# A change to a kernel

A Trainium2 kernel in raw Bass. Each change is traced through the code before it is run; then its result is given, and at the end why.

## The inputs

From the reference program:

~~~python
D_MODEL = 1024
BATCH = 1
SEQ = 1024
DEPTH = 1
DEC_BATCH = 8
DEC_SEQ = 16
PAST_LEN = 128
CHUNK = 64
Q_BLOCK = 128
HEAD_DIM = 64
SB_HEADS = 8
FOX_HEADS = 8
SB_WIDTH = SB_HEADS * HEAD_DIM
FOX_WIDTH = FOX_HEADS * HEAD_DIM
IN_WIDTH = 3 * SB_WIDTH + 3 * FOX_WIDTH + FOX_HEADS
N_GROUPS = 4
EXPERTS_PER_GROUP = 4
N_EXPERTS = N_GROUPS * EXPERTS_PER_GROUP
TOP_K = 2
EXPERT_HIDDEN = 256
N_MOD = 6
RMS_EPS = 1e-6
kernel_name = 'stickbreak_fox_hmoe_stream_step'
_drawn_inputs = setup_inputs
def setup_inputs(seed: int = 0) -> dict:
    key = jax.random.key(seed)
    ks = jax.random.split(key, 32)
    f32 = jnp.float32
    def nrm(k, shape, scale):
        return jax.random.normal(k, shape, f32) * scale
    d = D_MODEL
    return {
        'x_prompt': nrm(ks[0], (BATCH, SEQ, d), 1.0),
        'x_sample': nrm(ks[1], (DEC_BATCH, DEC_SEQ, d), 1.0),
        'cache_sb_k': nrm(ks[2], (DEPTH, DEC_BATCH, SB_HEADS, PAST_LEN, HEAD_DIM), 1.0),
        'cache_sb_v': nrm(ks[3], (DEPTH, DEC_BATCH, SB_HEADS, PAST_LEN, HEAD_DIM), 1.0),
        'cache_fox_k': nrm(ks[4], (DEPTH, DEC_BATCH, FOX_HEADS, PAST_LEN, HEAD_DIM), 1.0),
        'cache_fox_v': nrm(ks[5], (DEPTH, DEC_BATCH, FOX_HEADS, PAST_LEN, HEAD_DIM), 1.0),
        'cache_fox_logf': jax.nn.log_sigmoid(2.0 + nrm(ks[6], (DEPTH, DEC_BATCH, FOX_HEADS, PAST_LEN), 1.0)),
        'c_prompt': nrm(ks[7], (BATCH, d), 1.0),
        'c_sample': nrm(ks[8], (DEC_BATCH, d), 1.0),
        'w_ada': nrm(ks[9], (DEPTH, d, N_MOD * d), d ** -0.5),
        'b_ada': nrm(ks[10], (DEPTH, N_MOD * d), 0.01),
        'g_mix': 1.0 + nrm(ks[11], (DEPTH, d), 0.02),
        'w_in': nrm(ks[12], (DEPTH, d, IN_WIDTH), d ** -0.5),
        'b_f': 2.0 + nrm(ks[13], (DEPTH, FOX_HEADS), 0.1),
        'w_ba': nrm(ks[14], (DEPTH, SB_WIDTH, d), SB_WIDTH ** -0.5),
        'w_bb': nrm(ks[15], (DEPTH, FOX_WIDTH, d), FOX_WIDTH ** -0.5),
        'w_gate': nrm(ks[16], (DEPTH, d, 2 * d), d ** -0.5),
        'b_gate': nrm(ks[17], (DEPTH, 2 * d), 0.01),
        'w_out': nrm(ks[18], (DEPTH, d, d), d ** -0.5),
        'g_moe': 1.0 + nrm(ks[19], (DEPTH, d), 0.02),
        'w_rg': nrm(ks[20], (DEPTH, d, N_GROUPS), d ** -0.5),
        'b_rg': nrm(ks[21], (DEPTH, N_GROUPS), 0.01),
        'w_re': nrm(ks[22], (DEPTH, d, N_EXPERTS), d ** -0.5),
        'b_re': nrm(ks[23], (DEPTH, N_EXPERTS), 0.01),
        'w1': nrm(ks[24], (DEPTH, N_EXPERTS, d, EXPERT_HIDDEN), d ** -0.5),
        'w3': nrm(ks[25], (DEPTH, N_EXPERTS, d, EXPERT_HIDDEN), d ** -0.5),
        'w2': nrm(ks[26], (DEPTH, N_EXPERTS, EXPERT_HIDDEN, d), EXPERT_HIDDEN ** -0.5),
        'g_final': 1.0 + nrm(ks[27], (d,), 0.02),
    }
def setup_inputs(seed=0):
    import zlib
    import numpy as np
    out = dict(_drawn_inputs(seed))
    spreads = {}
    factors = {'b_gate': 22.662,
     'b_rg': 55.438,
     'b_re': 60.634,
     'g_final': 30.141,
     'g_mix': 2.779,
     'cache_fox_logf': 2.843,
     'g_moe': 3.749}
    for name, (base, spread) in spreads.items():
        noise = np.random.default_rng([zlib.crc32(name.encode()), seed]).standard_normal(out[name].shape)
        drawn = base * np.exp(spread * noise) if base else spread * noise
        out[name] = __import__('jax').numpy.asarray(drawn.astype(out[name].dtype))
    for name, factor in factors.items():
        out[name] = (out[name] * factor).astype(out[name].dtype)
    return out
~~~

## The kernel

This version passes the check below. Parts that the changes do not touch are left out, as marked.

~~~python
import concourse.bass as bass
from concourse import mybir
from contextlib import ExitStack
F32 = mybir.dt.float32
F32R = mybir.dt.float32r
BF16 = mybir.dt.bfloat16
I32 = mybir.dt.int32
ACT = mybir.ActivationFunctionType
ALU = mybir.AluOpType
AX = mybir.AxisListType.X
P = 128
D = 1024
KD = D // P
SEQ = 1024
NB, NQ, PAST = 8, 16, 128
T = SEQ + NB * NQ
TT = T // P
CH = 384
NC = T // CH
HD, H = 64, 8
PAIRS = H // 2
PASTS = NB * PAST
SB_Q, SB_K, SB_V = 0, 512, 1024
FX_Q, FX_K, FX_V, FX_F = 1536, 2048, 2560, 3072
NG, EG, NE, EH = 4, 4, 16, 256
# ... lines 26 to 31 left out
    def __init__(self, sem, base=0):
        self.sem, self.base, self.n = sem, base, 0
# ... lines 34 to 41 left out
def program(nc, x_prompt, x_sample, cache_sb_k, cache_sb_v, cache_fox_k, cache_fox_v, cache_fox_logf,
            c_prompt, c_sample, w_ada, b_ada, g_mix, w_in, b_f, w_ba, w_bb, w_gate, b_gate, w_out,
            g_moe, w_rg, b_rg, w_re, b_re, w1, w3, w2, g_final,
# ... lines 45 to 51 stand in the diff
    h2_d = scratch("h2_d", (T, D))
    slot_d = scratch("slot_d", (SLOTS, 1), I32)
    moe_d = scratch("moe_d", (SLOTS, D))
    top = ExitStack()
    def holder(ctx, stage):
        taken = []
        def give_back():
            nc.clear_and_free_semaphores(taken)
            nc.all_engine_barrier()
        def sem(name):
            taken.append(nc.alloc_semaphore(f"{stage}_{name}"))
            return taken[-1]
        if stage != "all":
            ctx.callback(give_back)
        sb = lambda name, shape, dt=F32: ctx.enter_context(nc.sbuf_tensor(f"{stage}_{name}", shape, dt))
        return sb, sem
    def cols(k, t):
        return slice(t * P, (t + 1) * P)
    with top:
        sb, sem = holder(top, "all")
        ident = sb("ident", [P, P])
# ... lines 73 to 77 left out
        G = top.enter_context(nc.psum_tensor("G", [P, 6, 512], F32))
        TB = top.enter_context(nc.psum_tensor("TB", [P, 2, 512], F32))
        def stage_start(xT):
            ctx = ExitStack()
            with ctx:
# ... lines 83 to 99 left out
                def _(sp):
# ... lines 101 to 106 left out
                    for t in range(TT):
                        if t >= 3:
                            sp.wait_ge(x_turned, t - 2)
                        src = x_prompt[0, t * P:(t + 1) * P, :] if t < TT - 1 else x_sample.rearrange("b i n -> (b i) n")
# ... lines 111 to 120 left out
                def _(pool):
                    pool.memset(ident[:], 0.0).then_inc(consts, 1)
                    pool.memset(ones[:], 1.0).then_inc(consts, 1)
                    pool.memset(eps[:], EPS).then_inc(consts, 1)
                    pool.wait_ge(consts, 3)
                    pool.affine_select(out=ident[:], in_=ident[:], compare_op=ALU.not_equal, fill=1.0, base=0,
                                       pattern=[[-1, P]], channel_multiplier=1).then_inc(ident_ready, 1)
                    pool.wait_ge(ident_ready, 1)
                    pool.tensor_copy(identb[:], ident[:]).then_inc(ident_ready, 1)
                @block.scalar
                def _(act):
                    act.wait_ge(c_in, 32)
                    act.activation(csig[:], crow[:], ACT.Sigmoid).then_inc(c_sig, 1)
                    for t in range(TT):
                        act.wait_ge(x_turned, t + 1)
                        act.activation(xT[:, 0:4, t * P:(t + 1) * P],
                                       G[:, 3 * (t % 2), :].rearrange("p (k n) -> p k n", n=P), ACT.Copy).then_inc(x_act, 1)
# ... lines 138 to 205 left out
                    def _(sp):
                        sp.dma_start(xT_d, xT[:]).then_inc(xT_out, 16)
                        sp.wait_ge(xT_out, 16)
                @block.tensor
                def _(pe):
                    for c in range(NC):
                        for k in range(KD):
                            pe.wait_ge(sq_ready, c * KD + k + 1)
                            pe.matmul(G[:, c, 0:CH], ones[:], sq[k % 2][:], start=k == 0, stop=k == KD - 1).then_inc(sq_used, 1)
# ... lines 215 to 240 left out
                    def low(k):
                        dve.wait_ge(hi_ready, k + 1)
                        dve.tensor_tensor(hlo[:, k, :], dst(k), hhi[:, k, :].bitcast(F32), ALU.subtract).then_inc(lo_ready, 1)
# ... lines 244 to 257 left out
        def stage_forget(hhi, hlo):
            ctx = ExitStack()
            with ctx:
# ... lines 261 to 293 left out
                def _(pool):
                    pool.memset(wfhi[:].bitcast(F32), 0.0).then_inc(padded, 1)
                    pool.memset(wflo[:].bitcast(F32), 0.0).then_inc(padded, 1)
                    pool.memset(zero[:], 0.0).then_inc(padded, 1)
# ... lines 298 to 311 left out
                def _(pe):
                    pe.wait_ge(wf_lo, 1)
                    for c in range(NC):
                        for k in range(KD):
                            for n, (w, h) in enumerate(((wfhi, hhi), (wfhi, hlo), (wflo, hhi))):
                                m = pe.matmul(G[:, c, 0:CH], w[:, k, :], h[:, k, c * CH:(c + 1) * CH],
                                              start=k == 0 and n == 0, stop=k == KD - 1 and n == 2)
                    m.then_inc(fg_done, 1)
                @block.vector
                def _(dve):
# ... lines 322 to 331 left out
                    for b in range(NB):
                        lo, new = SEQ + b * PAST, SEQ + PASTS + b * NQ
# ... lines 334 to 339 left out
        def stage_attend(fox, hhi, hlo):
            ctx = ExitStack()
            QC, KC_, VC = (FX_Q, FX_K, FX_V) if fox else (SB_Q, SB_K, SB_V)
            cache_k, cache_v = (cache_fox_k[0], cache_fox_v[0]) if fox else (cache_sb_k[0], cache_sb_v[0])
            k_p, v_p, k_s, v_s = (fxk_p, fxv_p, fxk_s, fxv_s) if fox else (sbk_p, sbv_p, sbk_s, sbv_s)
            with ctx:
                sb, sem = holder(ctx, "fox" if fox else "sb")
                wraw = [sb(f"wraw{j}", [P, KD, P]) for j in range(2)]
                whi = [sb(f"whi{j}", [P, KD, P], F32R) for j in range(2)]
                wlo = [sb(f"wlo{j}", [P, KD, P], F32R) for j in range(2)]
                raw = [sb(f"raw{j}", [P, T]) for j in range(3)]
                qhi = [sb(f"qhi{h}", [P, T], F32R) for h in range(2)]
                qlo = [sb(f"qlo{h}", [P, T], F32R) for h in range(2)]
                ks = [sb(f"ks{h}", [P, T], F32R) for h in range(2)]
                kc = [sb(f"kc{h}", [P, PASTS], F32R) for h in range(2)]
                kcache = sb("kcache", [P, NB, P])
# ... lines 356 to 362 stand in the diff
                mnew = sb("mnew", [P, P], BF16)
                mpast = sb("mpast", [P, PASTS], BF16)
                if fox:
                    nfb = sb("nfb", [P, 2, SEQ + PASTS + P])
                    mx = sb("mx", [P, 2])
                    ssum = sb("ssum", [P, 2])
                else:
                    R = sb("R", [P, T])
                    SC = sb("SC", [P, T + 1])
                    zer = sb("zer", [P, 1])
                w_in_ = [sem(f"w_in{j}") for j in range(2)]
                kcache_in, vcache_in, nfb_in = sem("kcache_in"), sem("vcache_in"), sem("nfb_in")
                masks, w_hi, w_lo, proj_done, raw_ready = sem("masks"), sem("w_hi"), sem("w_lo"), sem("proj_done"), sem("raw_ready")
                q_hi, q_lo, k_hi, k_lo, kc_done, kc_hi, kc_lo = (sem("q_hi"), sem("q_lo"), sem("k_hi"), sem("k_lo"),
                                                                 sem("kc_done"), sem("kc_hi"), sem("kc_lo"))
                turned, t_dve, t_act = sem("turned"), sem("t_dve"), sem("t_act")
                z_ready, s_ready, r_ready, scanned, w_ready, pv_done, y_ready = (sem("z_ready"), sem("s_ready"), sem("r_ready"), sem("scanned"),
                                                                                 sem("w_ready"), sem("pv_done"), sem("y_ready"))
                max_ready, neg_ready, rinv_ready = sem("max_ready"), sem("neg_ready"), sem("rinv_ready")
                kv_out, y_out = sem("kv_out"), sem("y_out")
# ... lines 383 to 389 stand in the diff
                uses = [(nblocks(t) + 3) // 4 for h, t in items]
                before = [sum(uses[:n]) for n in range(NI + 1)]
                KV_USES = 6
# ... lines 393 to 400 stand in the diff
                    pool.memset(mnew[:], 0.0).then_inc(masks, 1)
                    pool.memset(mpast[:], 0.0).then_inc(masks, 1)
                    step = Count(masks, 3)
                    pool.wait_ge(masks, 3)
                    strict = 0 if fox else -1
# ... lines 406 to 413 left out
                                                                pattern=[[NQ, NB], [0, n]], channel_multiplier=-1))
                    if not fox:
                        step.inc(pool.memset(zer[:], 0.0))
# ... lines 417 to 438 stand in the diff
                            sp.dma_start(kcache[:, :, h * HD:(h + 1) * HD], kv[:, bass.ds(i * 2 + h, 1), :, :].rearrange("k a b d -> k (a b) d"))\
                              .then_inc(kcache_in, 16)
                            sp.dma_start(vcache[:, :, h * HD:(h + 1) * HD], vv[:, bass.ds(i * 2 + h, 1), :, :].rearrange("k a b d -> k (a b) d"))\
                              .then_inc(vcache_in, 16)
                        if fox:
# ... lines 444 to 449 stand in the diff
                                sp.dma_start(o_p[0, 0, bass.ds(i * 2 + h, 1)].rearrange("a (t p) d -> p (a t) d", p=P),
                                             tok[:, 0:TT - 1, h * HD:(h + 1) * HD]).then_inc(kv_out, 16)
# ... lines 452 to 472 stand in the diff
                                    for c in range(NC):
# ... lines 474 to 479 stand in the diff
                            elif u < KV_USES + 2:
                                pe.wait_ge(t_dve, i * KV_USES + (u - 1))
                            else:
                                pe.wait_ge(t_act, i * before[NI] + (u - KV_USES - 1))
# ... lines 484 to 491 left out
                        def scores(n):
                            h, t = items[n]
                            g = zgroup(n)
                            if n == 0:
                                pe.wait_ge(q_lo, i * 4 + 4)
                                pe.wait_ge(k_lo, i * 2 + 2)
                                pe.wait_ge(raw_ready, i * 3 + 3)
# ... lines 499 to 505 stand in the diff
                                parts[-1] = (parts[-1][0], mdiag[:])
                            else:
                                parts = [(kc[h][:, lo:lo + 512], mpast[:, lo:lo + 512]) for lo in (0, 512)]
                                parts.append((ks[h][:, SEQ:T], mnew[:]))
                            for b, (key, mask) in enumerate(parts):
# ... lines 511 to 516 left out
                            m.then_inc(z_ready, 1)
                        def turn_weights(n):
                            h, t = items[n]
                            pe.wait_ge(w_ready, i * NI + (n + 1))
                            for u in range(uses[n]):
# ... lines 522 to 546 stand in the diff
                            m = pe.transpose(G[:, 3 + b // 4, (b % 4) * P:(b % 4 + 1) * P], kcache[:, b, :], ident[:])
# ... lines 548 to 575 stand in the diff
                            if j == 1:
                                for h in range(2):
                                    a = slice(h * HD, (h + 1) * HD)
                                    act.activation(ks[h][a, :], raw[1][a, :], ACT.Copy).then_inc(k_hi, 1)
                        act.wait_ge(kc_done, i + 1)
                        for h in range(2):
                            a = slice(h * HD, (h + 1) * HD)
                            act.activation(kc[h][a, :].rearrange("p (c n) -> p c n", n=512), G[a, 3:5, :], ACT.Copy).then_inc(kc_hi, 1)
                        def weigh(n):
                            h, t = items[n]
                            src = G[:, zgroup(n):zgroup(n) + 3, :].rearrange("p c n -> p (c n)")[:, 0:keys(t)]
                            if not fox:
# ... lines 588 to 619 stand in the diff
                            for half in range(2):
                                dve.tensor_tensor(qlo[h][half * HD:(half + 1) * HD, :], raw[0][a, :], qhi[h][a, :].bitcast(F32),
                                                  ALU.subtract).then_inc(q_lo, 1)
                        dve.wait_ge(k_hi, i * 2 + 2)
                        for h in range(2):
                            a, o = slice(h * HD, (h + 1) * HD), slice((1 - h) * HD, (2 - h) * HD)
                            dve.tensor_tensor(ks[h][o, :], raw[1][a, :], ks[h][a, :].bitcast(F32), ALU.subtract).then_inc(k_lo, 1)
                        def take_kv(tok, u0):
                            if u0 == 0:
                                dve.wait_ge(kv_out, i * KV_OUT)
                            for u in range(3):
                                nb = min(4, TT - 4 * u)
                                dve.wait_ge(turned, i * TURNS + (u0 + u + 1))
                                dve.tensor_copy(tok[:, 4 * u:4 * u + nb, :].rearrange("p b n -> p (b n)"),
                                                TB[:, (u0 + u) % 2, 0:nb * P]).then_inc(t_dve, 1)
                        take_kv(ktok, 0)
                        dve.wait_ge(kc_hi, i * 2 + 2)
                        for h in range(2):
                            a, o = slice(h * HD, (h + 1) * HD), slice((1 - h) * HD, (2 - h) * HD)
                            dve.tensor_tensor(kc[h][o, :].rearrange("p (c n) -> p c n", n=512), G[a, 3:5, :],
                                              kc[h][a, :].bitcast(F32).rearrange("p (c n) -> p c n", n=512),
                                              ALU.subtract).then_inc(kc_lo, 1)
# ... lines 642 to 644 left out
                        dve.wait_ge(y_out, i * 16)
                        def weigh(n):
                            h, t = items[n]
                            w = keys(t)
# ... lines 649 to 723 stand in the diff
                sb, sem = holder(ctx, "merge")
                kn = (KD, 4, KD, 4)
                wraw = [sb(f"mraw{j}", [P, kn[j], P]) for j in range(4)]
                whi = [sb(f"mhi{j}", [P, kn[j], P], F32R) for j in range(4)]
                wlo = [sb(f"mlo{j}", [P, kn[j], P], F32R) for j in range(4)]
                sg = [sb(f"sg{j}", [P, T]) for j in range(2)]
                w_in_ = [sem(f"mw_in{j}") for j in range(4)]
                w_hi, w_lo, prod_done, sg_ready, m_ready, mix_ready, mix_out = (sem("mw_hi"), sem("mw_lo"), sem("prod_done"), sem("sg_ready"),
# ... lines 732 to 737 left out
                def _(sp):
                    with sp.Fori(0, KD) as i:
                        for j in range(4):
                            sp.wait_ge(w_lo, i * 4)
                            sp.dma_start(wraw[j][:], srcs[j][:, :, bass.ds(i * P, P)]).then_inc(w_in_[j], 16)
                        sp.wait_ge(mix_ready, i + 1)
                        sp.dma_start(mix_d[bass.ds(i, 1)].rearrange("a p n -> (a p) n"), sg[0][:]).then_inc(mix_out, 16)
                    sp.wait_ge(mix_out, 16 * KD)
                @block.tensor
                def _(pe):
                    with pe.Fori(0, KD) as i:
                        for j in range(4):
# ... lines 750 to 752 left out
                            hi, lo, k0 = (hhi, hlo, 0) if j % 2 == 0 else (yhi, ylo, 4 * (j // 2))
# ... lines 754 to 760 left out
                def _(act):
                    with act.Fori(0, KD) as i:
# ... lines 763 to 767 left out
                        for j in range(2):
# ... lines 769 to 771 left out
                            act.activation(sg[j][:].rearrange("p (c n) -> p c n", n=CH), G[:, 0:3, 0:CH], ACT.Sigmoid,
                                           bias=vecT[:, bass.ds(i + (64 + 8 * j), 1)]).then_inc(sg_ready, 1)
# ... lines 774 to 804 left out
                def _(sp):
                    for k in range(KD):
                        if k >= 2:
                            sp.wait_ge(m_lo, k - 1)
                        sp.dma_start(mraw[k % 2][:], mix_d[k]).then_inc(mix_in[k % 2], 16)
                    sp.dma_start(xT[:], xT_d).then_inc(xT_in, 16)
                    with sp.Fori(0, KD // 2) as i:
                        for j in range(2):
                            sp.wait_ge(w_lo, i * 2)
                            sp.dma_start(wraw[j][:], wv[:, :, bass.ds(i * 2 * P + j * P, P)]).then_inc(w_in_[j], 16)
# ... lines 815 to 828 left out
                def _(act):
                    for k in range(KD):
                        act.wait_ge(mix_in[k % 2], 16 * (k // 2 + 1))
                        act.activation(mhi[:, k, :], mraw[k % 2][:], ACT.Copy).then_inc(m_hi, 1)
                    with act.Fori(0, KD // 2) as i:
                        for j in range(2):
                            act.wait_ge(w_in_[j], i * 16 + 16)
                            act.wait_ge(prod_done, i * 2)
                            act.activation(whi[j][:], wraw[j][:], ACT.Copy).then_inc(w_hi, 1)
# ... lines 838 to 868 left out
                bias = sb("bias", [P, NG + NE])
# ... lines 870 to 957 left out
                def _(act):
                    for s_in, s_out, v in ((exp_in, exp_out, geq[:]), (exp2_in, exp2_out, m2[:])):
                        act.wait_ge(s_in, 1)
                        act.activation(v, v, ACT.Exp).then_inc(s_out, 1)
                    for n in range(len(jobs)):
                        take(act, n, 0, lambda o, i: act.activation(o, i, ACT.Copy), r_act)
# ... lines 964 to 1064 left out
                def _(sp):
                    sp.dma_start(tok[:], slot_d.rearrange("(p j) a -> p (j a)", p=P)).then_inc(tok_in, 16)
                    with sp.Fori(0, LOOPS) as i:
                        for j in range(2):
                            e = sp.value_load(tile_expert[0:1, bass.ds(i * 2 + j, 1)], min_val=0, max_val=NE - 1)
                            sp.wait_ge(u_lo, i * 2 + j if j else i * 2)
                            sp.dma_start(ur[j][:, :, 0:EH], w1v[:, bass.ds(e, 1)].rearrange("p a k n -> p (a k) n")).then_inc(u_in[j], 16)
                            sp.dma_start(ur[j][:, :, EH:2 * EH], w3v[:, bass.ds(e, 1)].rearrange("p a k n -> p (a k) n")).then_inc(u_in[j], 16)
                            sp.wait_ge(d_lo, i * 2 + j if j else i * 2)
                            sp.dma_start(dr[j][:], w2v[:, bass.ds(e, 1)].rearrange("p a k n -> p (a k) n")).then_inc(d_in[j], 16)
# ... lines 1075 to 1169 left out
        def stage_final(slots, weights):
            ctx = ExitStack()
            with ctx:
# ... lines 1173 to 1204 left out
                def _(pool):
                    for t in range(TT):
                        if t >= 2:
                            pool.wait_ge(x2_ready, t - 1)
                        for c, (y, s) in enumerate(((y0, y0_in), (y1, y1_in))):
                            pool.indirect_dma_start(y[t % 2][:], None, moe_d, bass.IndirectOffsetOnAxis(ap=slots[:, c * TT + t:c * TT + t + 1], axis=0))\
                                .then_inc(s[t % 2], 16)
                @block.tensor
                def _(pe):
                    for s in range(2):
                        pe.wait_ge(wide_ready, s + 1)
                        for k in range(KD):
                            m = pe.transpose(G[:, 3 * s + k // 4, (k % 4) * P:(k % 4 + 1) * P], wide[:, k, :], ident[:])
                        m.then_inc(g_turned, 1)
                @block.scalar
                def _(act):
                    for t in range(TT):
                        act.wait_ge(x2_ready, t + 1)
                        act.activation(sqd[:], x1[t % 2][:], ACT.Square, accum_out=ss[:, t:t + 1]).then_inc(ss_ready, 1)
                        act.wait_ge(ss_ready, 2 * t + 1)
                        act.activation(ss[:, t:t + 1], ss[:, t:t + 1], ACT.Sqrt, bias=eps[:, 0:1], scale=1.0 / D).then_inc(ss_ready, 1)
                @block.vector
                def _(dve):
# ... lines 1228 to 1241 left out
                    def total(t):
# ... lines 1243 to 1249 left out
                        dve.tensor_tensor(x1[j][:], x1[j][:], y0[j][:], ALU.add).then_inc(x2_ready, 1)
                    def norm(t):
                        dve.wait_ge(ss_ready, 2 * t + 2)
                        step.then_wait(dve, dve.reciprocal(ss[:, t:t + 1], ss[:, t:t + 1]))
                        dve.scalar_tensor_tensor(x1[t % 2][:], x1[t % 2][:], ss[:, t:t + 1], gf[:], ALU.mult, ALU.mult).then_inc(o_ready, 1)
# ... lines 1255 to 1260 left out
        with mixers:
            hhi = mixers.enter_context(nc.sbuf_tensor("hhi", [P, KD, T], F32R))
            hlo = mixers.enter_context(nc.sbuf_tensor("hlo", [P, KD, T], F32R))
            with nc.sbuf_tensor("xT", [P, KD, T], F32) as xT:
                stage_start(xT)
                stage_norm(xT, SCALE1, SHIFT1, hhi, hlo)
            stage_forget(hhi, hlo)
# ... lines 1268 to 1274 stand in the diff
        tile_expert = sb("tile_expert", [P, SLOT_TILES], I32)
        with nc.sbuf_tensor("xT1", [P, KD, T], F32) as xT:
            stage_out(xT)
            with nc.sbuf_tensor("h2T", [P, KD, T], F32) as h2T:
# ... lines 1279 to 1302 left out
~~~

## The check

Each version is built for the chip and then run in the instruction-level simulator with its race detector on. The run must end, and the outputs must be finite and agree with the reference within bounds. A version can fail by a data race, a semaphore race, a deadlock, NaN or inf, wrong values, a read of memory that it has not written, or a refusal by the build. The simulator fills memory that was never written with NaN and refuses most reads of bytes that still belong to an earlier tile.

## Change 1, to the kernel above

~~~diff
--- before.py
+++ after.py
@@ -45,7 +45,7 @@
             y_prompt, y_sample, sbk_p, sbv_p, fxk_p, fxv_p, lf_p, sbk_s, sbv_s, fxk_s, fxv_s, lf_s):
     scratch = lambda name, shape, dt=F32: nc.dram_tensor(name, shape, dt, kind="Internal").ap()
     xT_d = scratch("xT_d", (P, KD, T))
-    y_d = scratch("y_d", (T, D))
+    y_d = scratch("y_d", (KD, P, T))
     nf_d = scratch("nf_d", (H, SEQ + PASTS + P))
     mix_d = scratch("mix_d", (KD, P, T))
     x1_d = scratch("x1_d", (T, D))
@@ -356,7 +356,7 @@
                 vcache = sb("vcache", [P, NB, P])
                 ktok = sb("ktok", [P, TT, P])
                 vtok = sb("vtok", [P, TT, P])
-                ytok = sb("ytok", [P, TT, P])
+                yT = sb("yT", [P, T])
                 S = [sb(f"S{i}", [P, T]) for i in range(2)]
                 WT = [sb(f"WT{i}", [P, TT, P]) for i in range(2)]
                 mdiag = sb("mdiag", [P, P], BF16)
@@ -383,7 +383,7 @@
                 waited_pool, waited_dve = sem("waited_pool"), sem("waited_dve")
                 block = ctx.enter_context(nc.Block())
                 w_v = w_in[0].rearrange("(k p) n -> p k n", p=P)
-                items = [(h, t) for h in range(2) for t in range(TT)]
+                items = [(h, t) for t in range(TT) for h in range(2)]
                 NI = len(items)
                 nblocks = lambda t: t + 1
                 keys = lambda t: P * nblocks(t)
@@ -393,8 +393,11 @@
                 TURNS = KV_USES + before[NI]
                 assert TURNS % 2 == 0
                 KV_OUT = 16 * 2 * (2 + NB)
+                z_read = max_ready if fox else s_ready
                 def zgroup(n):
                     return 3 * (n % 2)
+                def answer(t):
+                    return G[:, 2 + 3 * ((t + 1) % 2), 256:256 + P]
                 @block.gpsimd
                 def _(pool):
                     pool.memset(mdiag[:], 0.0).then_inc(masks, 1)
@@ -417,22 +420,27 @@
                         step.inc(pool.memset(SC[:, T:T + 1], 1.0))
                         with pool.Fori(0, PAIRS) as i:
                             for n, (h, t) in enumerate(items):
+                                pool.wait_ge(scanned, i * NI + n)
                                 pool.wait_ge(s_ready, i * NI + (n + 1))
-                                if n:
-                                    pool.wait_ge(scanned, i * NI + n)
-                                else:
-                                    pool.wait_ge(scanned, i * NI)
                                 pool.sem_inc(waited_pool)
-                                pool.tensor_scalar(R[:, 0:keys(t)], S[n % 2][:, 0:keys(t)], -1.0, 1.0, ALU.mult, ALU.add)\
+                                pool.tensor_scalar(R[:, 0:keys(t)], S[h][:, 0:keys(t)], -1.0, 1.0, ALU.mult, ALU.add)\
                                     .then_inc(r_ready, 1)
+                    else:
+                        with pool.Fori(0, PAIRS) as i:
+                            for n, (h, t) in enumerate(items):
+                                pool.wait_ge(rinv_ready, i * NI + (n + 1))
+                                pool.sem_inc(waited_pool)
+                                pool.tensor_scalar(S[h][:, 0:keys(t)], S[h][:, 0:keys(t)], ssum[:, n % 2:n % 2 + 1], 1.0,
+                                                   ALU.mult, ALU.mult).then_inc(w_ready, 1)
                 MASKS = 9 + (0 if fox else 2)
                 @block.sync
                 def _(sp):
-                    with sp.Fori(0, PAIRS) as i:
-                        for j, col in enumerate((QC, KC_, VC)):
-                            sp.wait_ge(w_lo, i * 3 + (1 if j == 2 else 0))
-                            sp.dma_start(wraw[j % 2][:], w_v[:, :, bass.ds(i * P + col, P)]).then_inc(w_in_[j % 2], 16)
-                        sp.wait_ge(pv_done, i * NI)
+                    def load_weights(i, j):
+                        sp.dma_start(wraw[j % 2][:], w_v[:, :, bass.ds(i * P + (QC, KC_, VC)[j], P)]).then_inc(w_in_[j % 2], 16)
+                    def turn(i, last):
+                        sp.wait_ge(w_lo, i * 3 + 1)
+                        load_weights(i, 2)
+                        sp.wait_ge(pv_done, i * TT)
                         kv = cache_k.rearrange("b h k d -> k h b d")
                         vv = cache_v.rearrange("b h k d -> k h b d")
                         for h in range(2):
@@ -444,6 +452,10 @@
                             for h in range(2):
                                 sp.dma_start(nfb[:, h, :], nf_d[bass.ds(i * 2 + h, 1), :].to_broadcast([P, SEQ + PASTS + P]))\
                                   .then_inc(nfb_in, 16)
+                        if not last:
+                            sp.wait_ge(w_lo, i * 3 + 3)
+                            load_weights(i + 1, 0)
+                            load_weights(i + 1, 1)
                         sp.wait_ge(t_dve, i * KV_USES + KV_USES)
                         for tok, o_p, o_s in ((ktok, k_p, k_s), (vtok, v_p, v_s)):
                             for h in range(2):
@@ -452,21 +464,23 @@
                             for b in range(NB):
                                 sp.dma_start(o_s[0, b, bass.ds(i * 2, 2)].rearrange("h q d -> q h d"),
                                              tok[b * NQ:(b + 1) * NQ, TT - 1, :].rearrange("q (h d) -> q h d", d=HD)).then_inc(kv_out, 16)
-                        sp.wait_ge(y_ready, i * NI + NI)
-                        sp.dma_start(y_d.rearrange("(t p) n -> p t n", p=P)[:, :, bass.ds(i * P + (512 if fox else 0), P)],
-                                     ytok[:]).then_inc(y_out, 16)
+                        sp.wait_ge(y_ready, i * TT + TT)
+                        sp.dma_start(y_d[bass.ds(i + (PAIRS if fox else 0), 1)].rearrange("a p n -> (a p) n"), yT[:]).then_inc(y_out, 16)
+                    load_weights(0, 0)
+                    load_weights(0, 1)
+                    with sp.Fori(0, PAIRS - 1) as i:
+                        turn(i, False)
+                    turn(PAIRS - 1, True)
                     sp.wait_ge(kv_out, PAIRS * KV_OUT)
                     sp.wait_ge(y_out, PAIRS * 16)
                 @block.tensor
                 def _(pe):
-                    pe.wait_ge(masks, MASKS)
-                    with pe.Fori(0, PAIRS) as i:
-                        def project(j):
+                    def project(i, j):
                             pe.wait_ge(w_lo, i * 3 + (j + 1))
                             if j == 2:
                                 pe.wait_ge(raw_ready, i * 3 + 1)
-                            elif j == 0:
-                                pe.wait_ge(y_ready, i * NI)
+                            elif j == 1:
+                                pe.wait_ge(y_ready, i * TT)
                             g = 3 * (j % 2)
                             for k in range(KD):
                                 for n, (w, hh) in enumerate(((whi, hhi), (whi, hlo), (wlo, hhi))):
@@ -474,6 +488,7 @@
                                         m = pe.matmul(G[:, g + c, 0:CH], w[j % 2][:, k, :], hh[:, k, c * CH:(c + 1) * CH],
                                                       start=k == 0 and n == 0, stop=k == KD - 1 and n == 2)
                             m.then_inc(proj_done, 1)
+                    def turn(i, last):
                         def bank_free(u):
                             if u < 2:
                                 pe.wait_ge(t_act, i * before[NI])
@@ -499,7 +514,7 @@
                             elif n == 1:
                                 pe.wait_ge(kc_lo, i * 2 + 2)
                             else:
-                                pe.wait_ge(y_ready, i * NI + (n - 1))
+                                pe.wait_ge(z_read, i * NI + (n - 1))
                             q = slice(t * P, (t + 1) * P)
                             if t < TT - 1:
                                 parts = [(ks[h][:, lo:min(lo + 512, keys(t))], None) for lo in range(0, keys(t), 512)]
@@ -522,25 +537,24 @@
                                 use = KV_USES + before[n] + u
                                 bank_free(use)
                                 for b in range(4 * u, min(4 * u + 4, nblocks(t))):
-                                    m = pe.transpose(TB[:, use % 2, (b % 4) * P:(b % 4 + 1) * P], S[n % 2][:, b * P:(b + 1) * P], ident[:])
+                                    m = pe.transpose(TB[:, use % 2, (b % 4) * P:(b % 4 + 1) * P], S[h][:, b * P:(b + 1) * P], ident[:])
                                 m.then_inc(turned, 1)
-                        def values(n):
-                            h, t = items[n]
-                            if n == 0:
+                        def values(t):
+                            if t == 0:
                                 pe.wait_ge(t_dve, i * KV_USES + KV_USES)
-                            if n == TT - 1:
+                            if t == TT - 1:
                                 pe.wait_ge(vcache_in, i * 32 + 32)
-                            out = G[:, zgroup(n) + 2, 256:256 + HD]
+                            if t >= 2:
+                                pe.wait_ge(y_ready, i * TT + (t - 1))
+                            pe.wait_ge(t_act, i * before[NI] + before[2 * t + 2])
                             for b in range(nblocks(t)):
-                                if b % 4 == 0:
-                                    pe.wait_ge(t_act, i * before[NI] + (before[n] + b // 4 + 1))
                                 src = vcache if t == TT - 1 and b < NB else vtok
-                                m = pe.matmul(out, WT[n % 2][:, b, :], src[:, b, h * HD:(h + 1) * HD],
-                                              start=b == 0, stop=b == nblocks(t) - 1)
+                                for h in range(2):
+                                    d = slice(h * HD, (h + 1) * HD)
+                                    m = pe.matmul(answer(t)[d, :], src[:, b, d], WT[h][:, b, :], start=b == 0, stop=b == nblocks(t) - 1)
                             m.then_inc(pv_done, 1)
-                        project(0)
-                        project(1)
-                        project(2)
+                        project(i, 1)
+                        project(i, 2)
                         turn_kv(1, 0)
                         pe.wait_ge(kcache_in, i * 32 + 32)
                         for b in range(NB):
@@ -548,28 +562,37 @@
                         m.then_inc(kc_done, 1)
                         turn_kv(2, 3)
                         scores(0)
-                        for n in range(NI):
-                            if n + 1 < NI:
-                                scores(n + 1)
+                        scores(1)
+                        for n, (h, t) in enumerate(items):
+                            if n + 2 < NI:
+                                scores(n + 2)
+                            if n == NI - 1 and not last:
+                                pe.wait_ge(z_read, i * NI + (NI - 1))
+                                pe.wait_ge(y_ready, i * TT + (TT - 1))
+                                project(i + 1, 0)
                             turn_weights(n)
-                            values(n)
+                            if h == 1:
+                                values(t)
+                    pe.wait_ge(masks, MASKS)
+                    project(0, 0)
+                    with pe.Fori(0, PAIRS - 1) as i:
+                        turn(i, False)
+                    turn(PAIRS - 1, True)
                 @block.scalar
                 def _(act):
-                    with act.Fori(0, PAIRS) as i:
-                        def high(j):
-                            act.wait_ge(w_in_[j % 2], i * 32 + 16 * (j // 2 + 1) if j % 2 == 0 else i * 16 + 16)
-                            act.activation(whi[j % 2][:], wraw[j % 2][:], ACT.Copy).then_inc(w_hi, 1)
-                        act.wait_ge(proj_done, i * 3)
-                        high(0)
-                        high(1)
+                    def high(i, j):
+                        act.wait_ge(w_in_[j % 2], i * 32 + 16 * (j // 2 + 1) if j % 2 == 0 else i * 16 + 16)
+                        act.activation(whi[j % 2][:], wraw[j % 2][:], ACT.Copy).then_inc(w_hi, 1)
+                    def turn(i, last):
                         for j in range(3):
                             act.wait_ge(proj_done, i * 3 + (j + 1))
                             if j == 0:
-                                high(2)
+                                high(i, 2)
                             act.activation(raw[j][:].rearrange("p (c n) -> p c n", n=CH), G[:, 3 * (j % 2):3 * (j % 2) + 3, 0:CH],
                                            ACT.Copy, scale=HD ** -0.5 if j == 0 else 1.0).then_inc(raw_ready, 1)
                             act.wait_ge(raw_ready, i * 3 + (j + 1))
                             if j == 0:
+                                act.wait_ge(z_ready, i * NI)
                                 for h in range(2):
                                     for half in range(2):
                                         act.activation(qhi[h][half * HD:(half + 1) * HD, :], raw[0][h * HD:(h + 1) * HD, :], ACT.Copy).then_inc(q_hi, 1)
@@ -588,32 +611,41 @@
                                 act.wait_ge(z_ready, i * NI + (n + 1))
                                 if n >= 2:
                                     act.wait_ge(turned, i * TURNS + (KV_USES + before[n - 1]))
-                                act.activation(S[n % 2][:, 0:keys(t)], src, ACT.Sigmoid).then_inc(s_ready, 1)
+                                act.activation(S[h][:, 0:keys(t)], src, ACT.Sigmoid).then_inc(s_ready, 1)
                             else:
                                 act.wait_ge(neg_ready, i * NI + (n + 1))
-                                act.activation(S[n % 2][:, 0:keys(t)], S[n % 2][:, 0:keys(t)], ACT.Exp, bias=mx[:, n % 2:n % 2 + 1],
-                                               accum_out=ssum[:, n % 2:n % 2 + 1]).then_inc(w_ready, 1)
+                                act.activation(S[h][:, 0:keys(t)], S[h][:, 0:keys(t)], ACT.Exp, bias=mx[:, n % 2:n % 2 + 1],
+                                               accum_out=ssum[:, n % 2:n % 2 + 1]).then_inc(s_ready, 1)
                         def take_turned(n):
                             h, t = items[n]
-                            if n >= 2:
-                                act.wait_ge(pv_done, i * NI + (n - 1))
+                            if t >= 1 and h == 0:
+                                act.wait_ge(pv_done, i * TT + t)
                             for u in range(uses[n]):
                                 act.wait_ge(turned, i * TURNS + (KV_USES + before[n] + u + 1))
                                 nb = min(4, nblocks(t) - 4 * u)
-                                act.activation(WT[n % 2][:, 4 * u:4 * u + nb, :].rearrange("p b n -> p (b n)"),
+                                act.activation(WT[h][:, 4 * u:4 * u + nb, :].rearrange("p b n -> p (b n)"),
                                                TB[:, (KV_USES + before[n] + u) % 2, 0:nb * P], ACT.Copy).then_inc(t_act, 1)
                         weigh(0)
+                        weigh(1)
                         for n in range(NI):
-                            if n + 1 < NI:
-                                weigh(n + 1)
                             take_turned(n)
+                            if n + 2 < NI:
+                                weigh(n + 2)
+                            if n == 4 and not last:
+                                high(i + 1, 0)
+                                high(i + 1, 1)
+                    high(0, 0)
+                    high(0, 1)
+                    with act.Fori(0, PAIRS - 1) as i:
+                        turn(i, False)
+                    turn(PAIRS - 1, True)
                 @block.vector
                 def _(dve):
-                    dve.wait_ge(masks, MASKS)
-                    with dve.Fori(0, PAIRS) as i:
-                        for j in range(3):
-                            dve.wait_ge(w_hi, i * 3 + (j + 1))
-                            dve.tensor_tensor(wlo[j % 2][:], wraw[j % 2][:], whi[j % 2][:].bitcast(F32), ALU.subtract).then_inc(w_lo, 1)
+                    def low(i, j):
+                        dve.wait_ge(w_hi, i * 3 + (j + 1))
+                        dve.tensor_tensor(wlo[j % 2][:], wraw[j % 2][:], whi[j % 2][:].bitcast(F32), ALU.subtract).then_inc(w_lo, 1)
+                    def turn(i, last):
+                        low(i, 2)
                         dve.wait_ge(q_hi, i * 4 + 4)
                         for h in range(2):
                             a = slice(h * HD, (h + 1) * HD)
@@ -649,75 +681,69 @@
                             if fox:
                                 src = G[:, zgroup(n):zgroup(n) + 3, :].rearrange("p c n -> p (c n)")[:, 0:w]
                                 f = nfb[:, h, 0:w] if t < TT - 1 else nfb[:, h, SEQ:SEQ + w]
-                                dve.wait_ge(z_ready, i * NI + (n + 1))
                                 if n >= 2:
                                     dve.wait_ge(turned, i * TURNS + (KV_USES + before[n - 1]))
+                                dve.wait_ge(z_ready, i * NI + (n + 1))
                                 dve.sem_inc(waited_dve)
-                                dve.tensor_tensor_reduce(out=S[n % 2][:, 0:w], in0=src, in1=f, scale=1.0, scalar=-3.0e38,
+                                dve.tensor_tensor_reduce(out=S[h][:, 0:w], in0=src, in1=f, scale=1.0, scalar=-3.0e38,
                                                          op0=ALU.add, op1=ALU.max, accum_out=mx[:, n % 2:n % 2 + 1]).then_inc(max_ready, 1)
                                 dve.wait_ge(max_ready, i * NI + (n + 1))
                                 dve.tensor_scalar(mx[:, n % 2:n % 2 + 1], mx[:, n % 2:n % 2 + 1], -1.0, None, ALU.mult).then_inc(neg_ready, 1)
                             else:
+                                dve.wait_ge(w_ready, i * NI + n)
                                 dve.wait_ge(r_ready, i * NI + (n + 1))
                                 lo = T - w
                                 back = SC[:, lo:T][:, ::-1]
-                                dve.wait_ge(w_ready, i * NI + n)
                                 dve.tensor_tensor_scan(back, R[:, 0:w][:, ::-1], zer[:, 0:1].to_broadcast([P, w]), 1.0, ALU.mult, ALU.add).then_inc(scanned, 1)
                                 dve.wait_ge(scanned, i * NI + (n + 1))
-                                dve.tensor_tensor(S[n % 2][:, 0:w], S[n % 2][:, 0:w], SC[:, lo + 1:T + 1], ALU.mult).then_inc(w_ready, 1)
-                        def finish(n):
-                            h, t = items[n]
-                            out, src = ytok[:, t, h * HD:(h + 1) * HD], G[:, zgroup(n) + 2, 256:256 + HD]
-                            if fox:
-                                dve.wait_ge(w_ready, i * NI + (n + 1))
-                                dve.reciprocal(ssum[:, n % 2:n % 2 + 1], ssum[:, n % 2:n % 2 + 1]).then_inc(rinv_ready, 1)
-                                dve.wait_ge(rinv_ready, i * NI + (n + 1))
-                                dve.wait_ge(pv_done, i * NI + (n + 1))
-                                dve.tensor_scalar(out, src, ssum[:, n % 2:n % 2 + 1], None, ALU.mult).then_inc(y_ready, 1)
-                            else:
-                                dve.wait_ge(pv_done, i * NI + (n + 1))
-                                dve.tensor_copy(out, src).then_inc(y_ready, 1)
-                        weigh(0)
-                        for n in range(NI):
-                            if n + 1 < NI:
-                                weigh(n + 1)
-                            finish(n)
-        def stage_turn_y(yhi, ylo):
+                                dve.tensor_tensor(S[h][:, 0:w], S[h][:, 0:w], SC[:, lo + 1:T + 1], ALU.mult).then_inc(w_ready, 1)
+                        def invert(n):
+                            dve.wait_ge(s_ready, i * NI + (n + 1))
+                            dve.reciprocal(ssum[:, n % 2:n % 2 + 1], ssum[:, n % 2:n % 2 + 1]).then_inc(rinv_ready, 1)
+                        def finish(t):
+                            dve.wait_ge(pv_done, i * TT + (t + 1))
+                            dve.tensor_copy(yT[:, t * P:(t + 1) * P], answer(t)).then_inc(y_ready, 1)
+                        for n in range(NI + 1):
+                            if n < NI:
+                                weigh(n)
+                            if fox and n >= 1:
+                                invert(n - 1)
+                            if n >= 3 and n % 2 == 1:
+                                finish((n - 3) // 2)
+                            if n == 6 and not last:
+                                low(i + 1, 0)
+                                low(i + 1, 1)
+                        finish(TT - 1)
+                    dve.wait_ge(masks, MASKS)
+                    low(0, 0)
+                    low(0, 1)
+                    with dve.Fori(0, PAIRS - 1) as i:
+                        turn(i, False)
+                    turn(PAIRS - 1, True)
+        def stage_split_y(yhi, ylo):
             ctx = ExitStack()
             with ctx:
-                sb, sem = holder(ctx, "turn_y")
-                yrow = [sb(f"yrow{i}", [P, D]) for i in range(3)]
-                yrow_in = [sem(f"yrow_in{i}") for i in range(3)]
-                y_turned, y_hi, y_lo = sem("y_turned"), sem("y_hi"), sem("y_lo")
+                sb, sem = holder(ctx, "split_y")
+                yraw = [sb(f"yraw{i}", [P, T]) for i in range(4)]
+                yraw_in = [sem(f"yraw_in{i}") for i in range(4)]
+                y_hi, y_lo = sem("y_hi"), sem("y_lo")
                 block = ctx.enter_context(nc.Block())
-                def banks(t):
-                    return G[:, 3 * (t % 2):3 * (t % 2) + 2, :].rearrange("p c (k n) -> p (c k) n", n=P)
                 @block.sync
                 def _(sp):
-                    for t in range(TT):
-                        if t >= 3:
-                            sp.wait_ge(y_turned, t - 2)
-                        sp.dma_start(yrow[t % 3][:], y_d[t * P:(t + 1) * P, :]).then_inc(yrow_in[t % 3], 16)
-                @block.tensor
-                def _(pe):
-                    for t in range(TT):
-                        pe.wait_ge(yrow_in[t % 3], 16 * (t // 3 + 1))
-                        if t >= 2:
-                            pe.wait_ge(y_lo, t - 1)
-                        for k in range(KD):
-                            m = pe.transpose(banks(t)[:, k, :], yrow[t % 3][:, k * P:(k + 1) * P], ident[:])
-                        m.then_inc(y_turned, 1)
+                    for k in range(KD):
+                        if k >= 4:
+                            sp.wait_ge(y_lo, k - 3)
+                        sp.dma_start(yraw[k % 4][:], y_d[k]).then_inc(yraw_in[k % 4], 16)
                 @block.scalar
                 def _(act):
-                    for t in range(TT):
-                        act.wait_ge(y_turned, t + 1)
-                        act.activation(yhi[:, :, t * P:(t + 1) * P], banks(t), ACT.Copy).then_inc(y_hi, 1)
+                    for k in range(KD):
+                        act.wait_ge(yraw_in[k % 4], 16 * (k // 4 + 1))
+                        act.activation(yhi[:, k, :], yraw[k % 4][:], ACT.Copy).then_inc(y_hi, 1)
                 @block.vector
                 def _(dve):
-                    for t in range(TT):
-                        dve.wait_ge(y_hi, t + 1)
-                        dve.tensor_tensor(ylo[:, :, t * P:(t + 1) * P], banks(t), yhi[:, :, t * P:(t + 1) * P].bitcast(F32),
-                                          ALU.subtract).then_inc(y_lo, 1)
+                    for k in range(KD):
+                        dve.wait_ge(y_hi, k + 1)
+                        dve.tensor_tensor(ylo[:, k, :], yraw[k % 4][:], yhi[:, k, :].bitcast(F32), ALU.subtract).then_inc(y_lo, 1)
         def stage_merge(hhi, hlo, yhi, ylo):
             ctx = ExitStack()
             with ctx:
@@ -1268,7 +1294,7 @@
             stage_attend(False, hhi, hlo)
             stage_attend(True, hhi, hlo)
             with nc.sbuf_tensor("yhi", [P, KD, T], F32R) as yhi, nc.sbuf_tensor("ylo", [P, KD, T], F32R) as ylo:
-                stage_turn_y(yhi, ylo)
+                stage_split_y(yhi, ylo)
                 stage_merge(hhi, hlo, yhi, ylo)
         slots = sb("slots", [P, 2 * TT], I32)
         weights = sb("weights", [P, 2, TT])
~~~

### Trace

**Step 1. Diff, in order.**
- `y_d` becomes `(KD, P, T)`; `ytok` becomes `yT [P, T]`.
- `items` becomes t-major, so n = 2t+h and n%2 = h; NI = 18.
- `z_read` and `answer(t)` are new: G bank 5 for even t, bank 2 for odd t, columns 256:384.
- Pool: SB waits reordered; a new fox loop scales S by `ssum` and increments `w_ready`.
- SP: loads for turn i+1 are prefetched; last turn peeled; `pv_done` and `y_ready` count TT per turn.
- PE: `project(i, j)` moves out; project(i+1, 0) runs inside turn i; two-ahead scores; transposed `values(t)`.
- ACT: `S[h]`, `WT[h]`, early `high`; fox exp increments `s_ready`.
- DVE: early `low`, `invert`, `finish(t)` per t.
- `stage_split_y` replaces `stage_turn_y`.

**Step 2. Layout of y.** `answer(t)[d, :]` receives `src[:, b, d]` as stationary [128 keys, 64] and `WT[h][:, b, :]` as moving [128 keys, 128 queries], so the result is [64 features, 128 queries]. The output partitions start at 0 or 64, legal column tiles. `yT` row h*64+d of pair i is feature i*128+h*64+d, the row of block i; fox adds PAIRS = 4, matching the old column offset 512. `stage_split_y` copies block k to `yhi[:, k, :]`. Its layout agrees with the old transposes.

**Step 3. Two open groups in one bank.** Within `values(t)` the loop interleaves h=0 and h=1 in one bank, each with `start=b == 0`. Does the second start clear the first's bits? The PSUM page of the Trainium skill says a start clears the bank only over the 32-partition quadrants written. Partitions 0:64 and 64:128 are different quadrants, so the partial sums survive. `m` is the h=1 matmul; the TensorE page gives program-order completion, so `pv_done` covers both.

**Step 4. Weight loads.** Before the loop, loads (0,0) and (0,1) are issued. Turn 0 waits `w_lo` 1, then loads j=2 into `wraw[0]`; it waits `w_lo` 3 and loads (1,0), (1,1). ACT's `high(1, 0)` waits `w_in_[0]` for 32+16 = 48: loads (0,0), (0,2), (1,0), each issued after the previous was consumed. `high(1, 1)` waits 32. `whi[0]` was last read by project(0, 2), and ACT already waited `proj_done` 3. The last turn neither loads nor projects ahead. `w_hi` and `w_lo` rise in j order 3i+1, 3i+2, 3i+3 on one engine each.

Could early `low` block? DVE reaches it at n=6 after weigh(6); ACT reaches `high` at n=4 after weigh(6), which in fox needs only `neg_ready` 7 from that same DVE weigh. No cycle.

**Step 5. Early project(i+1, 0).** It writes banks 0-2 at n=17, after `z_read` 17 (weigh(16) has read banks 0-2) and `y_ready` 8 (finish(7) has read bank 2). answer(8) is in bank 5. finish(7) runs on DVE at n=17 after weigh(17), whose scores(17) PE issued at n=15; values(7) also ran at n=15. So the wait can be met. ACT of the next turn overwrites `qhi` only after `act.wait_ge(z_ready, i * NI)`. project(i+1, 1) waits all 9 `y_ready`, covering banks 3-5.

**Step 6. One item in SB, n=2 (t=1, h=0).** scores(2) waits `s_ready` 1, so bank 0 was read. ACT weigh(2) waits `turned` 6+before[1] = 7, so `S[0]` was transposed. Pool waits `scanned` 2 and `s_ready` 3; DVE scan waits `w_ready` 2 and `r_ready` 3. PE transposes after `w_ready` 3. take_turned(2) waits `pv_done` 1: values(0) read both WT tiles. values(1) waits `t_act` before[4], at PE n=3. Last: finish(0..7) come at n=3..17 and finish(8) after the loop, nine increments in all.

**Step 7. Fox chain.** Max, negate, exp with `ssum`, `invert`, Pool multiply, `w_ready`. Does ACT's accum for n+2 overwrite `ssum[:, n%2]` before Pool reads it? weigh(n+2) on DVE waits `turned` through item n, which needed `w_ready` n+1 from Pool; ACT then waits `neg_ready` n+3. That is closed. For a cycle: DVE weigh(n) needs item n-2 transposed, needing invert(n-2), issued in iteration n-1. There is none. Pool's operands are all SBUF, with a [P, 1] fp32 scalar.

**Step 8. Buffers between turns.** `dve.wait_ge(y_out, i * 16)` stays ahead of the first finish, protecting `yT`. `kcache`, `vcache` and `nfb` reload after `pv_done` i*TT, past every reader. The y DMA waits all TT copies. `yT` is as large as `ytok`; `yraw` adds 4*4608 − 3*4096 = 6144 bytes per partition in a stage lighter than merge in weight buffers. `yraw[k%4]` is reloaded after `y_lo` k-3, which follows both readers.

**Step 9. Bank sharing of scores and answers.** Only t=8 has 1152 keys, so only scores(16) and (17) reach columns 0:128 of banks 2 and 5; answers use 256:384, disjoint bytes. values(7) in bank 2 waits `t_act` before[16]; take_turned(15) follows weigh(16) on ACT, so the read is over. values(8) in bank 5 likewise follows weigh(17).

The reverse direction: scores(16) against finish(5) in bank 2, scores(17) against finish(6) in bank 5. The old `y_ready` wait is gone. scores(17) waits `z_read` 16, and PE last saw `w_ready` 15; finish(6) comes on DVE after weigh(15). No wait orders these two. The bytes do not meet, and the starting matmul clears bits and keeps data, so values are right. The PSUM page does call a TensorE write beside a VectorE read in one bank and quadrant a collision when simultaneous. In SB the score write comes after eight transposes and two 512-column parts, finish(6) after a scan and a multiply; overlap is possible, not certain.

**Step 10. Weighing.** No byte race, cycle, unwritten read or wrong layout was found. The one open place is step 9, a same-bank pair without order, harmless to data and a failure (B) only if the bank accesses coincide or are judged per bank. The riskiest new access otherwise is project(i+1, 0) into banks 0-2, closed by `pe.wait_ge(y_ready, i * TT + (TT - 1))`. A pass is forecast, with B the likeliest failure.

Verdict before the run: it passes the check (chance of passing: 59 in 100).

### Result

The version failed with a data race.

~~~text
PsumBankConflict: PSUM bank conflict (core 0): PE WRITE(G) and the earlier DVE READ(G) both use PSUM bank 2, partitions 0-31, and nothing orders them: the earlier instruction is DVE instruction #136 and engine PE is only synchronized with DVE instructions through #135.
Prior Instruction I-3191 : DVE TensorCopy wait:S[sb_pv_done]>=R[DVE_tmp_3188] out=[dt.float32@sb_yT_set+640:[[1152, 128], [1, 128]]] in=[dt.float32@G_set+1280:[[3072, 128], [1, 128]]]  update:S[sb_y_ready]++1
Current Instruction I-1800 :  PE Matmult out=[dt.float32@G_set+1024:[[3072, 128], [1, 128]]] in=[dt.float32r@sb_ks0_set+1024:[[1152, 128], [1, 128]], dt.float32r@sb_qhi0_set+1024:[[1152, 128], [1, 128]]] start_tensor_calc=True stop_tensor_calc=False tile_size=(128, 128) tile_position=(0, 0) 
~~~

## Trying a fix

Step 9 found this. The PE write at `G_set+1024` with `ks0_set+1024` is scores(16) in bank 2; DVE #136, reading `G_set+1280` into `yT_set+640`, is finish(5). PE knows DVE only through #135. Bank 5 has the twin pair, scores(17) and finish(6).

~~~diff
--- before.py
+++ after.py
@@ -521,4 +521,5 @@
                                 parts[-1] = (parts[-1][0], mdiag[:])
                             else:
+                                pe.wait_ge(y_ready, i * TT + (TT - 3 + h))
                                 parts = [(kc[h][:, lo:lo + 512], mpast[:, lo:lo + 512]) for lo in (0, 512)]
                                 parts.append((ks[h][:, SEQ:T], mnew[:]))
~~~

scores(16) now waits for six finishes and scores(17) for seven, in both attend stages. The needed values(5) and values(6) were issued at n=11 and n=13, and finish(6) needs only scores(15), issued at n=13, so no cycle arises. Later readers of banks 2 and 5 are ordered through `t_act` and `pv_done`. No space changes. The remaining risk is a fault in later turns, fox or `stage_split_y` that the early stop hid. Chance of passing: 82 in 100.

The patched version passed the check.

The run confirms that the two waits end the bank conflict and deadlock nothing; the patched version was not run on a chip. The patch cures the fault. It gives up the overlap of the last two scores with finish(5) and finish(6); in fox the wait for finish(5) adds nothing. "finish(6) needs only scores(15)" is false: it also waits for values(6), and weigh(15) waits for item 13's transposes. PE issues both at n=13, before scores(17) at n=15, so there is still no cycle.

## Why change 1 failed

Rule, from the PSUM page of the Trainium skill: accesses by two engines collide per bank and quadrant, even at disjoint columns, so they need an order. Before the change `pe.wait_ge(y_ready, i * NI + (n - 1))` gave it. On a chip a coincidence raises `PSUM_COLLISION` and mostly gives the reader wrong data; no run here shows whether they coincide there.

The trace in hindsight. Step 9 named the exact pair, "scores(16) against finish(5) in bank 2", and saw that no wait orders its twin, scores(17) against finish(6). It then went wrong with "so values are right", and step 10 with "harmless to data". The PSUM page denies this: in a collision at disjoint columns the reader mostly gets wrong data. The check also has a race detector, which needs only a missing order, so judging overlap by durations was beside the point. Step 10 therefore ranked a found fault below a pass.

Step 9 worked through only scores(17) against finish(6) and left the earlier pair untraced. In fox, `z_read` is `max_ready`: 15 comes from weigh(14), after finish(5) on DVE, so that pair is ordered; 16 comes from weigh(15), before finish(6), so that one was open too. The patched version orders both pairs in both stages.

To carry over. When a PSUM wait on the last reader is replaced by a wait on another event, check every accessor of each bank and quadrant, whatever its columns; an unordered pair of engines there is a fault, not a timing question.
